# A change to a kernel

A Trainium2 kernel in raw Bass. Each change is traced through the code before it is run; then its result is given, and at the end why.

## The inputs

From the reference program:

~~~python
D_MODEL = 1024
BATCH = 1
SEQ = 256
DEPTH = 2
DEC_BATCH = 1
DEC_SEQ = 1024
PAST_LEN = 512
GRID_W = 64
HEAD_DIM = 64
NA_HEADS = 4
NA_KH = 8
NA_KW = 16
DIFF_HEADS = 4
DIFF_QK_DIM = 32
DIFF_V_DIM = 2 * DIFF_QK_DIM
FNET_GROUPS = 4
FNET_GROUP_DIM = 64
SWA_HEADS = 4
SWA_KV_HEADS = 2
SWA_WINDOW = 128
D_FF = 4 * D_MODEL
Q_BLOCK = 128
ROPE_BASE = 10000.0
NORM_EPS = 1e-6
NEG_INF = -1e30
NA_WIDTH = NA_HEADS * HEAD_DIM
DIFF_QK_WIDTH = DIFF_HEADS * 2 * DIFF_QK_DIM
DIFF_WIDTH = DIFF_HEADS * DIFF_V_DIM
FNET_WIDTH = FNET_GROUPS * FNET_GROUP_DIM
SWA_WIDTH = SWA_HEADS * HEAD_DIM
SWA_KV_WIDTH = SWA_KV_HEADS * HEAD_DIM
MIX_WIDTH = NA_WIDTH + DIFF_WIDTH + FNET_WIDTH + SWA_WIDTH
IN_WIDTH = 3 * NA_WIDTH + 2 * DIFF_QK_WIDTH + DIFF_WIDTH + FNET_WIDTH + SWA_WIDTH + 2 * SWA_KV_WIDTH
kernel_name = 'hybrid_diffusion_prefix_trunk_step'
~~~

The reference program's inputs, by name, type and shape:

~~~text
x_prompt: float32 [1, 256, 1024]
x_sample: float32 [1, 1024, 1024]
cache_na_k: float32 [1, 2, 512, 4, 64]
cache_na_v: float32 [1, 2, 512, 4, 64]
cache_diff_k: float32 [1, 2, 512, 4, 64]
cache_diff_v: float32 [1, 2, 512, 4, 64]
cache_swa_k: float32 [1, 2, 512, 2, 64]
cache_swa_v: float32 [1, 2, 512, 2, 64]
c: float32 [1, 1024]
c_ctx: float32 [1024]
w_ada: float32 [2, 1024, 6144]
b_ada: float32 [2, 6144]
norm1_g: float32 [2, 1024]
norm2_g: float32 [2, 1024]
w_in: float32 [2, 1024, 2304]
na_rpb: float32 [2, 4, 15, 31]
diff_lq1: float32 [2, 32]
diff_lk1: float32 [2, 32]
diff_lq2: float32 [2, 32]
diff_lk2: float32 [2, 32]
diff_subln_g: float32 [2, 64]
w_fourier: float32 [2, 256, 256]
swa_sink: float32 [2, 4]
w_out: float32 [2, 1024, 1024]
w_mlp1: float32 [2, 1024, 4096]
w_mlp2: float32 [2, 4096, 1024]
final_g: float32 [1024]
~~~

## The kernel

This version passes the check below. Parts that the changes do not touch are left out, as marked.

~~~python
import math
from collections import namedtuple
from contextlib import ExitStack
import numpy as np
import concourse.bass as bass
from concourse import mybir
F32 = mybir.dt.float32
F32R = mybir.dt.float32r
ALU = mybir.AluOpType
ACT = mybir.ActivationFunctionType
AX = mybir.AxisListType
P = 128
# ... lines 13 to 18 left out
GRID_W, NA_KH, NA_KW = 64, 8, 16
# ... lines 20 to 26 left out
CHUNKS = [(0, 512), (512, 512), (1024, 256)]
# ... lines 28 to 30 left out
QS = float(HD) ** -0.5
NU_IN, NU_OUT, NB = W_IN // UW, D // UW, D_FF // UW
U_LAYER = NU_IN + NU_OUT + 2 * NB
IN_UNITS = [("t", "A", "q"), ("t", "A", "k"), ("n", "na_v", 0), ("t", "B", "q"), ("t", "B", "k"), ("n", "df_v", 256),
            ("n", "fc", 512), ("t", "D", "q"), ("t", "D", "kv")]
BR, BC = 2 * NA_KH - 1, 2 * NA_KW - 1
# ... lines 37 to 63 left out
    for kind, d in enumerate((32, HD)):
# ... lines 65 to 94 left out
def table_col(t, row, key_side):
    d = 2 * t - row + NA_KH - 1 if key_side else row - 2 * t + NA_KH - 1
    return (d - 1) * GRID_W if at_edge(t) else INNER0 + (d - 3) * GRID_W
def attention_jobs():
    jobs = []
    for v, (kind, h2, s) in enumerate((("B", 0, 0), ("B", 0, 1), ("B", 1, 0), ("B", 1, 1),
# ... lines 101 to 104 left out
def row_pieces(kind, c):
# ... lines 106 to 108 left out
    for t in range(4):
        tt = 4 * c + t
        if kind == "B":
# ... lines 112 to 129 left out
def key_steps(kind, c):
# ... lines 131 to 133 left out
    for kt in range(LAT // P):
        if kind == "B":
# ... lines 136 to 150 left out
JOBS = attention_jobs()
NJ = len(JOBS)
def n_pieces(j):
    return len(row_pieces(JOBS[j][0], JOBS[j][3]))
def n_steps(j):
    return len(key_steps(JOBS[j][0], JOBS[j][3]))
PIECES = sum(n_pieces(j) for j in range(NJ))
STEPS = sum(n_steps(j) for j in range(NJ))
PIECE0 = [sum(n_pieces(i) for i in range(j)) for j in range(NJ + 1)]
STEP0 = [sum(n_steps(i) for i in range(j)) for j in range(NJ + 1)]
NV = NJ // NCH
ROW_LEAD, PIECE_LEAD, HEAD_LEAD = 2, 3, 4
SUM_SLOTS, SUM_LAG = 2, 2
def slots():
    out = []
    for j in range(NJ):
# ... lines 167 to 171 left out
FIRST_SLOT = [next(s for s in range(NS) if SLOTS[s][0] == j) for j in range(NJ)] + [NS]
SLOT_OF = {STEP0[j] + i: s for s, (j, steps) in enumerate(SLOTS) for i in steps}
def piece_slots():
    need = [0] * NS
    for j in range(NJ):
# ... lines 177 to 182 left out
    for v in range(2, NV):
        for s in range(FIRST_SLOT[(v - 1) * NCH] + HEAD_LEAD - (JOBS[v * NCH][0] != "B")):
# ... lines 185 to 189 left out
PIECE_JOB = [(j, p) for j in range(NJ) for p in range(n_pieces(j))]
STEP_JOB = [(j, i) for j in range(NJ) for i in range(n_steps(j))]
MAXIMA_AT = [next((s for s in range(NS) if PIECE0[j + 1] - 1 in SLOT_PIECES[s]), -1) for j in range(NJ)]
ROW_AT = [max(FIRST_SLOT[j] - ROW_LEAD, -1) for j in range(NJ)]
assert all(MAXIMA_AT[j] < ROW_AT[j] or ROW_AT[j] < 0 for j in range(NJ)) and len(set(ROW_AT)) == NJ
TAKE_AT = [FIRST_SLOT[j + 1] + 1 for j in range(NJ)]
def ring_turns():
    turns = []
    for s in range(-1, NS):
        if s in ROW_AT:
            turns.append(("row", ROW_AT.index(s)))
# ... lines 201 to 205 left out
def score_bank(what):
    return 2 + 2 * (TURN[what] % 2)
def sum_groups():
    gs = []
    for j, (kind, _, _, c, _) in enumerate(JOBS):
        n = n_steps(j)
        g = 2 * SUM_SLOTS if kind == "B" and c < 2 else n
# ... lines 213 to 226 left out
DEN_AT = [SUM_AT[SUM_LAST[j]] + 1 for j in range(NJ)]
def in_groups():
    gs = []
    caches = [dict(form="cache", kind=kind, row=rows, unit=-1, col=LAT, n=PAST, dst=("k", kind, rows))
              for kind, rows in (("A", 0), ("A", 128), ("B", 0), ("B", 128), ("D", 0))]
    def column(u, c, m):
        form, kind, what = IN_UNITS[u]
        c0, n = CHUNKS[c]
# ... lines 235 to 242 left out
        gs.append(dict(form="rope" if rope else "t", col=LAT + PAST if keys and c == 2 else c0, kind=kind,
                       scale=QS if (what == "q" and kind != "B") else 1.0, dst=(what[0], kind, m * P), **g))
# ... lines 245 to 250 left out
    for u, (form, kind, what) in enumerate(IN_UNITS):
# ... lines 252 to 314 left out
X_ALL = [max(X_OUT[x] for x in range(NX_IN) if x % 2 == s) for s in range(2)]
FKT = HALF // P
F_DMAS = 14
BIAS_PARTS = [[(a, 0, 1 - a, FULL_ROWS) for a in range(2)] + [(a, INNER0 + (a + w) * GRID_W, 3 + w, NA_KH) for a in range(2)]
              for w in range(2)]
STRIPS = [[(8, 49, 0, 1, NA_KW), (0, 8, 0, 0, NA_KW), (57, 7, 48, 0, NA_KW)],
          [(7, 49, 0, 1, NA_KW), (0, 7, 1, 1, 8), (56, 8, 49, 1, 8), (0, 16, 0, 0, 8), (48, 16, 56, 0, 8)]]
def check_strips():
    col = np.arange(GRID_W)
    cstart = np.clip(col - NA_KW // 2, 0, GRID_W - NA_KW)
    cmask = (col[None, :] >= cstart[:, None]) & (col[None, :] < cstart[:, None] + NA_KW)
    for mask, strips in ((cmask, STRIPS[0]), (cmask.T, STRIPS[1])):
        got = np.zeros_like(mask)
        for o, n, i, st, w in strips:
            for x in range(n):
                got[o + x, i + st * x:i + st * x + w] = True
        assert (got == mask).all()
check_strips()
ADDS = [(j, i) for j in range(NJ) for i, s in enumerate(key_steps(JOBS[j][0], JOBS[j][3])) if s[3] is not None]
ADD_INDEX = {ji: n for n, ji in enumerate(ADDS)}
NADD = len(ADDS)
ADD0 = [sum(1 for a in ADDS if a[0] < j) for j in range(NJ + 1)]
VALUES_OF = [0, 0, 1, 1, 2, 3, 4, 5]
VALUES_FIRST = [v == 0 or VALUES_OF[v] != VALUES_OF[v - 1] for v in range(NV)]
HEAD_DMAS = [0 if v == 0 else {"B": 12 + 2 * (v < 3), "A": 2, "D": 3}[JOBS[v * NCH][0]] for v in range(NV)]
HEAD_IN = [16 * sum(HEAD_DMAS[u] for u in range(v + 1) if u % 2 == v % 2) for v in range(NV)]
HEAD_ALL = [HEAD_IN[NV - 2], HEAD_IN[NV - 1]]
# ... lines 342 to 348 stand in the diff
SCALE_AT = {FIRST_SLOT[(v + 1) * NCH] + 8: v for v in range(NV - 1)}
PAIR_AT = {FIRST_SLOT[(v + 1) * NCH] + 9 + min(c, 1): v for v in PAIRS if v < NV - 1 for c in range(2)}
PAIR_CHUNKS = {s: ((0,) if s == FIRST_SLOT[(v + 1) * NCH] + 9 else (1, 2)) for s, v in PAIR_AT.items()}
A_TAB = 7 * 16
D_JOBS = [j for j in range(NJ) if JOBS[j][0] == "D"]
T_USES = [sum(1 for i in range(NT) if i % 2 == b) for b in range(2)]
B_STORED = [sum(1 for g in GROUPS if g.get("hi", -1) % 2 == b and 0 <= g.get("hi", -1) <=
                max(x["hi"] for x in GROUPS if "hi" in x and x["kind"] == "B")) for b in range(2)]
N_USES = [sum(1 for i in range(NN) if i % 2 == b) for b in range(2)]
R_USES = [sum(1 for i in range(NR) if i % 2 == b) for b in range(2)]
UNITS_AT = [(0, 1, 2, 3), (0, 1, 2, 3), (2, 0, 3, 1)]
OUT_GROUPS = [(c, u, m) for c in range(NCH) for u in UNITS_AT[c] for m in range(2)]
OUT_LAST = [2 * (NU_OUT * 2 + UNITS_AT[2].index(u) + 1) for u in range(NU_OUT)]
Q_LAYER = NU_OUT * NCH * 2 + NB * NCH * KT
M_LAYER = NB * NCH * 2
NORMS = 2 * DEPTH + 1
FT = KT * NCH
PHASES = 1
NX = 6 * D // NB
NXB = NX // P
TOE_FIRST, TOE_SECOND = 4 * 3 * 2, 4 * 2
TOE_DMAS = TOE_FIRST + TOE_SECOND
CACHE_AT = [g["i"] for g in GROUPS if g["form"] == "cache"]
U_GROUPS = [[g["i"] for g in GROUPS if g["unit"] == u] for u in range(NU_IN)]
LOAD_AT = [{U_GROUPS[u][0]: u + 2 for u in range(NU_IN - 2)} for _ in range(DEPTH)]
LO_AT = [{U_GROUPS[u][3]: u + 2 for u in range(NU_IN - 2)} for _ in range(DEPTH)]
for _t, _u, _at in ((LOAD_AT, 3, 10), (LOAD_AT, 4, U_GROUPS[2][2]), (LO_AT, 2, 9), (LO_AT, 3, U_GROUPS[2][1]),
# ... lines 376 to 385 left out
def trunk(nc, I, O):
    ctx = ExitStack()
    ctx.enter_context(nc.allow_non_contiguous_dma(reason="small vectors are laid over the partitions"))
    def sem(name):
        return ctx.enter_context(nc.semaphore(name))
# ... lines 391 to 401 left out
    def put(name, shape, dt=F32):
        ap, cur["c"] = at(name, shape, dt, cur["c"])
        cur["c"] = -(-cur["c"] // 32) * 32
        return ap
# ... lines 406 to 416 left out
    ident_r = put("ident_r", [P, P], F32R)
# ... lines 418 to 515 left out
    for s in range(NP_RING - 1):
        a, off = at(f"prob{s}", [P, 2, 512], F32, off)
        prob.append(a)
    w_f, off = at("w_f", [P, 2, 256], F32, off)
    assert off <= W0
    na_q, _ = at("na_q", [P, 2, TABLE], F32, W0)
    na_k, _ = at("na_k", [P, 2, TABLE], F32, W0 + 16384)
    first_q, first_k, first_mp = [], [], []
    for l in range(DEPTH):
        first_q.append([])
        first_k.append([])
        for x in range(2):
            a, off = at(f"first_q{l}{x}", [P, TOK], F32R, W0 + (36864 if x and l else (l + x) * 16384))
            b, _ = at(f"first_k{l}{x}", [P, KEYS], F32R, off)
            first_q[l].append(a)
            first_k[l].append(b)
        first_mp.append(at(f"first_mp{l}", [P, 2, 4, 4], F32, W0 + l * 16384 + 12288)[0])
    off = W0 + 36864
    o_b, off = at("o_b", [P, 2, TOK], F32, off)
    o_ad, off = at("o_ad", [P, TOK], F32, off)
    a, off = at("prob_last", [P, 2, 512], F32, off)
    prob.append(a)
    assert off <= C0
    cur["c"] = TMP
    swa_q, swa_k = put("swa_q", [P, 384]), put("swa_k", [P, 384])
    sink_rows = put("sink_rows", [P, 2, HD])
    sink_pair = put("sink_pair", [P, 2])
    sel_m = put("sel_m", [P, P], F32R)
# ... lines 544 to 549 stand in the diff
    o_raw = [put(f"o_raw{i}", [P, TOK]) for i in range(2)]
    rden = put("rden", [P, TOK])
    den_c, den_1, den_r = (put("den_c", [P, 2, TOK // P]), put("den_1", [P, 2, TOK // P]), put("den_r", [P, 2, TOK // P]))
    p_sink = put("p_sink", [P, 512])
    sn_t = [prob[x // 2][:, x % 2] for x in range(2 * NCH - 1)] + [p_sink]
    ao_hi = [put(f"ao_hi{i}", [P, 512], F32R) for i in range(NAO_RING)]
    ao_lo = [put(f"ao_lo{i}", [P, 512], F32R) for i in range(NAO_RING)]
    fin_xr = temps[1].xr
    y_nat, _ = at("y_nat", [P, TOK // P, D], F32, W0)
    bank = ctx.enter_context(nc.psum_tensor("bank", [P, 8, 512], F32))
    def scratch(name, shape):
        return nc.dram_tensor(name, shape, F32).ap()
    s_q = {k: scratch(f"s_q{k}", [2, 256, TOK]) for k in "ABD"}
    s_k = {k: scratch(f"s_k{k}", [2, 256 if k != "D" else P, KEYS]) for k in "ABD"}
    s_v = scratch("s_v", [TOK, 1024])
    s_o = scratch("s_o", [2, D, TOK])
    s_den, s_rden = scratch("s_den", [16, TOK]), scratch("s_rden", [16, TOK])
    s_ones = scratch("s_ones", [1, KEYS])
    s_toe = scratch("s_toe", [DEPTH, 4, 2, GRID_W, BR * GRID_W])
    toe_neg, toe_in = sem("toe_neg"), sem("toe_in")
    phase, ones_in = sem("phase"), sem("ones_in")
    seen = sem("seen")
    const_in = sem("const_in")
    xin = [sem(f"xin{i}") for i in range(NCH)]
    late_in, zeroed = sem("late_in"), sem("zeroed")
    cond_rdy, cond_e, cond_d = sem("cond_rdy"), sem("cond_e"), sem("cond_d")
    ada_in = [sem(f"ada_in{i}") for i in range(4)]
    ada_rows, ada_copied, ada_cols, ada_mods = sem("ada_rows"), sem("ada_copied"), sem("ada_cols"), sem("ada_mods")
    half_in, half_used = [sem(f"half_in{i}") for i in range(2)], [sem(f"half_used{i}") for i in range(2)]
    bcol_in = sem("bcol_in")
    nx_in, nx_mac, nx_sum, nx_mods = sem("nx_in"), sem("nx_mac"), sem("nx_sum"), sem("nx_mods")
    xt_full, xt_free = sem("xt_full"), sem("xt_free")
    small_in, small_rdy, mod_rdy = sem("small_in"), sem("small_rdy"), sem("mod_rdy")
    stage_full, whi_rdy, wlo_rdy, w_used = sem("stage_full"), sem("whi_rdy"), sem("wlo_rdy"), sem("w_used")
    n_acc = sem("n_acc")
    n_sq, n_squ, n_std, n_rs, n_t, n_hi, n_lo = (sem("n_sq"), sem("n_squ"), sem("n_std"), sem("n_rs"), sem("n_t"),
                                                 sem("n_hi"), sem("n_lo"))
    z_full = sem("z_full")
    zf_rdy, rp_full, rp_1, rp_2, zr_rdy, zhi_rdy, zlo_rdy = (sem("zf_rdy"), sem("rp_full"), sem("rp_1"), sem("rp_2"),
                                                             sem("zr_rdy"), sem("zhi_rdy"), sem("zlo_rdy"))
    z_out = [sem(f"z_out{i}") for i in range(2)]
    vn_rdy = sem("vn_rdy")
    zv_rdy, xn_rdy, xn_out = sem("zv_rdy"), sem("xn_rdy"), [sem(f"xn_out{i}") for i in range(2)]
    vn_out = [sem(f"vn_out{i}") for i in range(2)]
    rope_in = [sem(f"rope_in{i}") for i in range(2)]
    cache_in = sem("cache_in")
    f_in = sem("f_in")
    f_flip, f_fold = sem("f_flip"), sem("f_fold")
    f_gp, f_g, f_full, f_ev, f_o, f_hi, f_lo = (sem("f_gp"), sem("f_g"), sem("f_full"), sem("f_ev"), sem("f_o"), sem("f_hi"),
                                                sem("f_lo"))
    a_init, a_tab, identr_rdy = sem("a_init"), sem("a_tab"), sem("identr_rdy")
    head_in = [sem(f"head_in{i}") for i in range(2)]
# ... lines 602 to 609 stand in the diff
    den_out = [sem(f"den_out{i}") for i in range(2)]
    den_in, den_rdy, rden_out, rden_in = sem("den_in"), sem("den_rdy"), sem("rden_out"), sem("rden_in")
    ao_h, ao_l, o_diff = sem("ao_h"), sem("ao_l"), sem("o_diff")
    ao_out = [sem(f"ao_out{i}") for i in range(NAO_RING)]
    den_inv = sem("den_inv")
    sn_sq, sn_full, sn_std, sn_r, sn_o = sem("sn_sq"), sem("sn_full"), sem("sn_std"), sem("sn_r"), sem("sn_o")
    lam_d, lam_e = sem("lam_d"), sem("lam_e")
    o_in = [sem(f"o_in{i}") for i in range(NCH)]
    q_full, q_free = sem("q_full"), sem("q_free")
    p1_full, r_rdy, sqr_rdy, mhi_rdy, mlo_rdy = (sem("p1_full"), sem("r_rdy"), sem("sqr_rdy"), sem("mhi_rdy"),
                                                 sem("mlo_rdy"))
    y_full, y_ev, y_out = sem("y_full"), sem("y_ev"), sem("y_out")
    def pair_index(v, c):
        return (PAIRS.index(v) if v < NV - 1 else NAO // NCH - 1) * NCH + c
    def settle(e):
        e.sem_inc(seen, 1)
    def barrier(e, k):
        settle(e)
        e.drain().then_inc(phase, 1)
        e.wait_ge(phase, 5 * k)
        settle(e)
    def head_tiles(l, v):
        if v == 0:
            return tuple(zip(first_q[l], first_k[l]))
        return (q1[v % 2], k1[v % 2]), (q2[v % 2], k2[v % 2])
    def load_first(e, l, x):
        q, k = head_tiles(l, 0)[x]
        for row, pq, pk in ((0, 0, 0), (32, 1, 0), (64, 0, 1)):
            e.dma_start(q[row:row + 32].bitcast(F32), s_q["B"][pq, x * 64:x * 64 + 32]).then_inc(early_in[x], 16)
            e.dma_start(k[row:row + 32].bitcast(F32), s_k["B"][pk, x * 64:x * 64 + 32]).then_inc(early_in[x], 16)
        e.dma_start(k[96:97].bitcast(F32), ones_row(KEYS)).then_inc(early_in[x], 16)
    def load_head(e, l, v):
        kind, h2, half, _, _ = JOBS[v * NCH]
# ... lines 643 to 646 left out
        if kind == "B":
            for x, (q, k) in enumerate(head_tiles(l, v)):
                r0 = (2 * h2 + x) * 64 + half * 32
                for row, pq, pk in ((0, 0, 0), (32, 1, 0), (64, 0, 1)):
                    e.dma_start(q[row:row + 32].bitcast(F32), s_q["B"][pq, r0:r0 + 32]).then_inc(S, 16)
                    e.dma_start(k[row:row + 32].bitcast(F32), s_k["B"][pk, r0:r0 + 32]).then_inc(S, 16)
# ... lines 653 to 668 left out
    def load_values(e, l, v):
        kind, h2, _, _, _ = JOBS[v * NCH]
# ... lines 671 to 673 left out
        c0, n = {"A": (h2 * P, P), "B": (256 + h2 * P, P), "D": (896 + h2 * HD, HD)}[kind]
        cache = {"A": I["cache_na_v"], "B": I["cache_diff_v"], "D": I["cache_swa_v"]}[kind]
        heads = slice(h2, h2 + 1) if kind == "D" else slice(2 * h2, 2 * h2 + 2)
# ... lines 677 to 718 left out
    def acc0(nn, c):
        return ACC.index((nn, c)) * (KT - 1)
# ... lines 721 to 725 left out
        c0, n = CHUNKS[c]
# ... lines 727 to 730 left out
        c0, n = CHUNKS[c]
# ... lines 732 to 751 left out
    def root(act, nn, c):
# ... lines 753 to 755 left out
        act.activation(temps_of(nn).std[:, :n], bank[:, sum_bank(nn, c), :n], ACT.Sqrt, bias=eps_c, scale=1.0 / D
                       ).then_inc(n_std, 1)
    def upper_norm(act, nn, c, k):
        c0, n = CHUNKS[c]
# ... lines 760 to 778 left out
        c0, n = CHUNKS[c]
# ... lines 780 to 790 left out
        c0, n = CHUNKS[c]
# ... lines 792 to 812 left out
    def _(sp):
# ... lines 814 to 839 left out
        for l in range(DEPTH):
# ... lines 841 to 859 left out
            cache_src = {"A": I["cache_na_k"], "B": I["cache_diff_k"], "D": I["cache_swa_k"]}
            def store(g):
# ... lines 862 to 880 left out
                if g["form"] != "n":
                    s = g["hi"] % 2
                    sp.wait_ge(zlo_rdy, l * NT + g["hi"] + 1)
                    what, kind, row = g["dst"]
                    dst = (s_q if what == "q" else s_k)[kind]
                    for part, src in ((0, z_hi[s]), (1, z_lo[s])):
                        sp.dma_start(dst[part, row:row + P, g["col"]:g["col"] + g["n"]],
# ... lines 888 to 897 left out
            for g in GROUPS:
                if g["i"] == U_GROUPS[1][5] or g["i"] - 2 in CACHE_AT[:-1]:
                    x = CACHE_AT.index(g["i"] - 2) + 1 if g["i"] - 2 in CACHE_AT else 0
# ... lines 901 to 903 left out
                    sp.dma_start(cache_n, cache_src[b["kind"]][0, l].rearrange("(t p) h d -> p t (h d)", p=P)[
                        :, :, b["row"]:b["row"] + P]).then_inc(cache_in, 16)
# ... lines 906 to 911 left out
                if g["form"] == "rope":
# ... lines 913 to 920 left out
                    kd = 0 if g["kind"] == "B" else 1
# ... lines 922 to 964 left out
            def denominators_out(j):
                c0, n = CHUNKS[JOBS[j][3]]
                v = JOBS[j][4]
                sp.wait_ge(den_ev, l * NJ + j + 1)
# ... lines 969 to 971 left out
            def denominators_in(v):
                for b in range(2):
                    sp.wait_ge(den_out[b], 32 * (l * NJ // 2 + len([j for j in range((v + 1) * NCH) if j % 2 == b])))
# ... lines 975 to 985 left out
            def store_out(kind, h2, c):
# ... lines 987 to 989 left out
                r0 = {"A": 0, "B": 256, "D": 768}[kind] + h2 * P
# ... lines 991 to 1001 left out
            for v in range(NV):
                kind, h2 = JOBS[v * NCH][:2]
                if kind == "D" and h2 == 0:
                    sp.wait_ge(s1_max, l * 2 * PIECES + 2 * PIECE0[v * NCH])
# ... lines 1006 to 1021 left out
                if v == NV - 1:
                    sp.wait_ge(s1_max, l * 2 * PIECES + 2 * PIECE0[v * NCH])
# ... lines 1024 to 1043 left out
                if v - 1 in PAIRS:
                    for cc in range(NCH):
                        store_out(JOBS[(v - 1) * NCH][0], JOBS[(v - 1) * NCH][1], cc)
                denominators_out(v * NCH + 1)
            denominators_out(NJ - 1)
            denominators_in(NV - 1)
            store_out("B", 0, 0)
            reciprocals(NV - 1)
            for x in range(1, 2 * NCH):
                store_out("B", x % 2, x // 2)
            for cc in range(NCH):
                store_out(JOBS[NJ - 1][0], JOBS[NJ - 1][1], cc)
# ... lines 1056 to 1095 left out
        sp.wait_ge(y_out, (TOK // P) * 16)
    SMALL0, SMALL = 0, 8
    @block.gpsimd
    def _(pool):
        pool.sem_inc(mhi_rdy, CREDIT)
        pool.sem_inc(rp_2, CREDIT)
        for l in range(DEPTH):
            if l == 0:
                pool.wait_ge(xt_full, FT)
                hi_unit(pool, l, 0, 0, None)
                hi_unit(pool, l, 1, 1, None)
            def turned(g):
                r = g["ri"]
                pool.wait_ge(zf_rdy, l * NR + r + 1)
                pool.wait_ge(rope_in[r % 2], l * R_USES[r % 2] * 16 + (r // 2 + 1) * 16)
                pool.wait_ge(zr_rdy, l * NR + r + 1)
                pool.tensor_tensor(rp2[r % 2], zf[r % 2], rope_t[r % 2][:, 0], ALU.mult).then_inc(rp_2, 1)
            for g in GROUPS:
                if g["i"] and GROUPS[g["i"] - 1]["form"] == "rope":
                    turned(GROUPS[g["i"] - 1])
                if g.get("first_of_unit") and g["unit"] + 2 < NU_IN:
                    u = g["unit"] + 2
                    if l == 0 and u == 2:
                        pool.wait_ge(half_used[1], NADA - NADA1)
                    elif u == 2:
                        pool.wait_ge(n_lo, l * (2 * NCH * KT) + (NCH * KT + CREDIT))
                    hi_unit(pool, l, u, unit_slot(u, l), unit_prev(u))
# ... lines 1123 to 1131 stand in the diff
                pool.wait_ge(rden_in, (l * NV + v + 1) * 32)
                if kind != "B":
                    done = sum(1 for p in PAIRS if p < v) * NCH
                    if done:
                        pool.wait_ge(ao_h, l * NAO + done)
                        pool.wait_ge(ao_l, l * NAO + done)
                    settle(pool)
                    pool.tensor_tensor(o_ad, raw, rden, ALU.mult).then_inc(o_mul, 1)
                elif half == 0:
                    pool.tensor_tensor(o_b[:, h2], raw, rden, ALU.mult).then_inc(o_mul, 1)
                else:
                    pool.wait_ge(o_mul, l * NV + v)
                    settle(pool)
                    pool.tensor_tensor(raw, raw, rden, ALU.mult).then_inc(o_diff, 1)
                    pool.wait_ge(o_diff, l * 2 + h2 + 1)
                    pool.tensor_tensor(o_b[:, h2], o_b[:, h2], raw, ALU.add).then_inc(o_mul, 1)
            def add_step(s):
                j, i = STEP_JOB[s]
                _, q0, n, _ = key_steps(JOBS[j][0], JOBS[j][3])[i]
                g = SUM_OF[s]
                total = acc[g % 2][:, :, q0:q0 + n]
                pool.wait_ge(p_rdy, l * STEPS + s + 1)
                if opens_sum(s - 1):
                    if g >= 2:
                        pool.wait_ge(den_full, l * NSUM + g - 1)
                    pool.tensor_tensor(total, prob[(s - 1) % NP_RING][:, :, :n], prob[s % NP_RING][:, :, :n], ALU.add
                                       ).then_inc(p_add, 1)
# ... lines 1159 to 1161 left out
            for s in range(STEPS):
                if SLOT_OF[s] in SCALE_AT and s == STEP0[SLOTS[SLOT_OF[s]][0]] + SLOTS[SLOT_OF[s]][1][0]:
                    scale(SCALE_AT[SLOT_OF[s]])
                if not opens_sum(s):
                    add_step(s)
            scale(NV - 1)
# ... lines 1168 to 1229 left out
    def _(act):
# ... lines 1231 to 1234 left out
        act.activation(cond_t[:, 0], cond, ACT.Exp, scale=-1.0).then_inc(cond_e, 1)
        def expand(l, h, r, strip):
            row = BR * GRID_W
# ... lines 1238 to 1240 left out
            dst = bass.AP(tensor=s_toe.tensor, offset=((l * 4 + h) * 2 + r) * GRID_W * row + o * row + i,
                          ap=[[GRID_W, BR], [row + st, n], [1, w]])
            act.dma_start(dst, src).then_inc(toe_in, 16)
        def copy_rows(n):
# ... lines 1245 to 1249 left out
            act.activation(m_row[0:98, n % 4], bank[0:98, 2 + n % 2 if n < NADA1 else 7, :], ACT.Copy).then_inc(ada_copied, 1)
# ... lines 1251 to 1261 left out
        for l in range(DEPTH):
            def upper(g, src):
# ... lines 1264 to 1266 left out
                act.activation(z_hi[s][:, :g["n"]], src[:, :g["n"]], ACT.Copy, scale=g.get("scale", 1.0)
                               if g["form"] != "rope" else 1.0).then_inc(zhi_rdy, 1)
            def evacuate(g):
                act.wait_ge(z_full, l * NG + g["i"] + 1)
                src = bank[:, g["i"] % 4]
                if "turn" in g:
                    act.activation(zv[g["xi"] % 2][:, g["turn"]:g["turn"] + g["n"]], src[:, :g["n"]], ACT.Copy
# ... lines 1274 to 1276 left out
                elif g["form"] == "rope":
# ... lines 1278 to 1280 left out
                    act.activation(zf[r % 2], src, ACT.Copy, scale=g["scale"]).then_inc(zf_rdy, 1)
                elif g["form"] == "x":
# ... lines 1283 to 1285 left out
                    act.activation(xn[x % 2], src, ACT.Copy).then_inc(xn_rdy, 1)
                elif g["form"] == "n":
# ... lines 1288 to 1290 left out
                    act.activation(vn[s], src[:, :UW], ACT.Copy).then_inc(vn_rdy, 1)
# ... lines 1292 to 1297 left out
                for k in range(KT):
                    upper_norm(act, 0, 0, k)
            for k in range(KT):
                upper_norm(act, l * 2, 1, k)
            for g in GROUPS:
                if g["i"] == 4:
                    if l:
                        root(act, l * 2, 2)
                    for k in range(KT):
                        upper_norm(act, l * 2, 2, k)
                evacuate(g)
                if l == 0 and g["i"] - 1 in ADA_AT:
                    copy_rows(ADA_AT[g["i"] - 1])
                if 2 <= g["i"] < 6:
                    h = g["i"] - 2
                    act.dma_start(s_toe[l, h].rearrange("r c x -> (r c) x"), I["k_neg"]).then_inc(toe_neg, 16)
                x = g["i"] - 8
                if x == 0:
                    act.wait_ge(toe_neg, (l + 1) * 4 * 16)
                if 0 <= x < len(first):
                    expand(*first[x])
                x -= len(first) + 8
                if x == 0:
                    act.wait_ge(toe_in, (l * TOE_DMAS + TOE_FIRST) * 16)
                if 0 <= x < len(second):
                    expand(*second[x])
            barrier(act, l * PHASES + 1)
# ... lines 1325 to 1340 stand in the diff
                si = STEP0[j] + i
                out = prob[si % NP_RING][:, :, :n]
                if tab is None:
                    if si >= NP_RING:
                        act.wait_ge(pv_done, l * STEPS + si - NP_RING + 1)
                        act.wait_ge(p_add, l * NADDED + ADDED[si - NP_RING])
                        settle(act)
                    act.wait_ge(s2_full, l * STEPS + si + 1)
                    b = score_bank(("step", si))
                    src = bank[:, b:b + 2, :n]
                else:
                    act.wait_ge(s2_add, l * NADD + ADD_INDEX[(j, i)] + 1)
                    src = out
                act.activation(out, src, ACT.Exp, scale=FS if kind == "B" else 1.0).then_inc(p_rdy, 1)
            def sink_row(j):
                _, h2, _, c, v = JOBS[j]
                n = CHUNKS[c][1]
                x = D_JOBS.index(j)
                if x:
# ... lines 1360 to 1366 stand in the diff
                s = idx % NAO_RING
                if idx >= NAO_RING:
                    act.wait_ge(ao_out[s], l * (NAO // NAO_RING) * 32 + (idx // NAO_RING) * 32)
                act.activation(ao_hi[s][:, :n], src, ACT.Copy).then_inc(ao_h, 1)
            def upper_pair(v, c):
                c0, n = CHUNKS[c]
                act.wait_ge(o_mul, l * NV + v + 1)
                upper_out(pair_index(v, c), o_ad[:, c0:c0 + n], n)
            def take(j):
                c0, n = CHUNKS[JOBS[j][3]]
                v = JOBS[j][4]
                act.wait_ge(pv_done, l * STEPS + STEP0[j + 1])
                if v >= 2:
                    act.wait_ge(o_mul, l * NV + v - 1)
                act.activation(o_raw[v % 2][:, c0:c0 + n], bank[:, 6, :n], ACT.Copy).then_inc(o_free, 1)
            def take_sum(j):
                n = CHUNKS[JOBS[j][3]][1]
                act.wait_ge(den_full, l * NSUM + SUM_LAST[j] + 1)
                if j >= 2:
# ... lines 1386 to 1391 stand in the diff
                if s in DEN_AT:
                    j = DEN_AT.index(s)
                    take_sum(j)
                    if j + 1 in D_JOBS:
                        sink_row(j + 1)
                if s in ROW_AT:
                    max_row(ROW_AT.index(s))
# ... lines 1399 to 1404 stand in the diff
            act.wait_ge(p_add, (l + 1) * NADDED)
            settle(act)
            for x in range(2 * NCH):
                c, h2 = divmod(x, 2)
                c0, n = CHUNKS[c]
                act.wait_ge(pv_done, (l + 1) * STEPS)
                act.activation(sn_t[x][:, :n], o_b[:, h2, c0:c0 + n], ACT.Square).then_inc(sn_sq, 1)
            for x in range(2 * NCH):
                n = CHUNKS[x // 2][1]
                act.wait_ge(sn_full, l * 6 + x + 1)
                act.activation(sn_t[x][:, :n], bank[:, x % 2, :n], ACT.Sqrt, bias=eps_c, scale=1.0 / HD).then_inc(sn_std, 1)
            def transformed(x):
                act.wait_ge(f_full, l * 7 + x + 1)
                act.activation(f_ab[x][:, 0:HALF], bank[:, 2 + x], ACT.Copy).then_inc(f_ev, 1)
            def upper_sub(x):
                n = CHUNKS[x // 2][1]
                act.wait_ge(sn_o, l * 6 + x + 1)
                upper_out(NAO - NCH * 3 + x, sn_t[x][:, :n], n)
            def upper_fourier(c):
                c0, n = CHUNKS[c]
                for m in range(2):
                    act.wait_ge(f_o, (l * NCH + c) * 2 + m + 1)
                    act.activation(h_hi[:, 4 + m, c0:c0 + n], bank[:, (0 if c == 1 else 6) + m, :n], ACT.Copy).then_inc(f_hi, 1)
            for x in range(3):
                upper_sub(x)
                transformed(x)
            transformed(3)
            for m in range(2):
                act.wait_ge(f_full, l * 7 + 4 + m + 1)
                act.activation(f_col[:, m:m + 1], bank[:, m, 0:1], ACT.Copy).then_inc(f_ev, 1)
# ... lines 1435 to 1439 left out
            for x in range(4):
                act.wait_ge(f_full, l * 7 + 7)
                act.activation(f_ab[x][:, HALF:HALF + SEQ], bank[:, 2 + x, :SEQ], ACT.Copy).then_inc(f_ev, 1)
# ... lines 1443 to 1473 left out
            def row(i):
# ... lines 1475 to 1477 left out
                act.activation(y_nat[:, 4 * c:4 * c + n // P, k * P:(k + 1) * P],
                               bank[:, i % 4, :n].rearrange("p (t f) -> p t f", f=P), ACT.Copy).then_inc(y_ev, 1)
# ... lines 1480 to 1489 left out
            for k in range(KT):
                square(2, k)
                if last:
                    row(k)
# ... lines 1494 to 1496 left out
            if last:
                for i in range(KT, NCH * KT):
                    if i == KT + 4:
                        root(act, nn, 2)
                    row(i)
    @block.vector
    def _(dve):
# ... lines 1504 to 1518 left out
        dve.tensor_copy(ident_r, ident).then_inc(identr_rdy, 1)
# ... lines 1520 to 1535 left out
        for l in range(DEPTH):
# ... lines 1537 to 1567 left out
            def lower(g, src, scale):
# ... lines 1569 to 1571 left out
                dve.scalar_tensor_tensor(out=z_lo[s][:, :n], in0=src[:, :n], scalar=scale, in1=z_hi[s][:, :n].bitcast(F32),
                                         op0=ALU.mult, op1=ALU.subtract).then_inc(zlo_rdy, 1)
            def evacuate(g):
                if g["form"] in ("t", "cache"):
                    lower(g, bank[:, g["i"] % 4], g.get("scale", 1.0))
# ... lines 1577 to 1594 left out
            for g in GROUPS:
# ... lines 1596 to 1615 left out
                for p, x in EARLY_AT.get(g["i"], ()):
                    n = EARLY.index((p, x))
                    t, y = row_pieces("B", 0)[p][:2]
                    dve.wait_ge(s1_full, l * 2 * PIECES + n + 1)
                    dve.tensor_reduce(first_mp[l][:, x, t, y:y + 1], bank[:, 6 + n % 2], AX.X, ALU.max).then_inc(s1_max, 1)
# ... lines 1621 to 1623 left out
            def piece(j, p):
                kind, h2, _, c, v = JOBS[j]
# ... lines 1626 to 1628 left out
                if p == 0 and j >= 2:
                    dve.wait_ge(m_col, l * NJ + j - 1)
# ... lines 1631 to 1637 left out
                for x in range(2):
                    dve.wait_ge(s1_full, l * 2 * PIECES + 2 * g0 + x + 1)
                    src = bank[:, x, :n]
                    if tab is None:
                        dve.tensor_reduce(mp[j % 2][:, x, t, y:y + 1], src, AX.X, ALU.max).then_inc(s1_max, 1)
                    else:
                        table = na_q[:, x, tab:tab + n] if kind == "A" else swa_q[:, tab:tab + n]
                        dve.tensor_tensor_reduce(src, src, table, 1.0, 3.0 * NEG, ALU.add, ALU.max,
                                                 mp[j % 2][:, x, t, y:y + 1]).then_inc(s1_max, 1)
            def maxima(j):
                kind, _, _, c, _ = JOBS[j]
                dve.wait_ge(s1_max, l * 2 * PIECES + 2 * PIECE0[j + 1])
                if j >= 2:
                    dve.wait_ge(m_rowp, l * NJ + j - 1)
                src = mp[j % 2] if j else first_mp[l]
                for t0, t1, np_ in tile_runs(kind, c):
                    most = dve.tensor_reduce(mcol[j % 2][:, :, t0:t1], src[:, :, t0:t1, 0:np_ + (kind == "D")], AX.X, ALU.max)
                most.then_inc(m_col, 1)
            def add_bias(j, i):
                kind, h2, _, c, _ = JOBS[j]
                _, q0, n, tab = key_steps(kind, c)[i]
                si = STEP0[j] + i
                b, out = score_bank(("step", si)), prob[si % NP_RING]
# ... lines 1661 to 1673 left out
            def invert(v):
# ... lines 1675 to 1677 left out
                if JOBS[v * NCH][2] == 0:
                    dve.reciprocal(den_r, den_c).then_inc(den_rdy, 1)
                else:
                    dve.reciprocal(den_1, den_c).then_inc(den_inv, 1)
                    dve.wait_ge(den_inv, l * 2 + JOBS[v * NCH][1] + 1)
# ... lines 1683 to 1865 left out
    def _(pe):
# ... lines 1867 to 1921 left out
        for l in range(DEPTH):
            def in_group(g):
# ... lines 1924 to 1938 left out
                if g["form"] == "cache":
                    pe.wait_ge(cache_in, l * 80 + (CACHE_AT.index(i) + 1) * 16)
# ... lines 1941 to 1956 left out
                for k in range(KT):
                    if g["form"] == "n":
                        t = slice(g["t"] * P, (g["t"] + 1) * P)
                        w = slice(k * UW, (k + 1) * UW)
                        x, mm = three(out, h_hi[:, k, t], h_lo[:, k, t], w_hi[s][:, w], w_lo[s][:, w], k == 0, k == KT - 1)
                    else:
                        w = slice(k * UW + g["m"] * P, k * UW + (g["m"] + 1) * P)
                        c0, n = CHUNKS[g["c"]]
                        t = slice(c0, c0 + n)
# ... lines 1966 to 1969 left out
            def swapped(g):
# ... lines 1971 to 1973 left out
                pe.matmul(bank[:, 4 + r % 2], swap[:, 0 if g["kind"] == "B" else 1], zf[r % 2], start=True, stop=True
# ... lines 1975 to 1985 left out
            for g in GROUPS:
# ... lines 1987 to 2001 left out
                for p, x in EARLY_AT.get(g["i"], ()):
                    n = EARLY.index((p, x))
                    t, _, key0, _, _ = row_pieces("B", 0)[p]
                    q, k = head_tiles(l, 0)[x]
                    if p == 0:
                        pe.wait_ge(early_in[x], (l + 1) * EARLY_DMAS * 16)
                    if n >= 2:
                        pe.wait_ge(s1_max, l * 2 * PIECES + n - 1)
                    pe.matmul(bank[:, 6 + n % 2], q[0:96, t * P:(t + 1) * P], k[0:96, key0:key0 + 512], start=True, stop=True
                              ).then_inc(s1_full, 1)
            barrier(pe, l * PHASES + 1)
            def piece(j, p):
                kind, _, _, c, v = JOBS[j]
                t, _, key0, n, _ = row_pieces(kind, c)[p]
                b = v % 2
                if c == 0 and p == 0:
                    pe.wait_ge(head_in[b], l * HEAD_ALL[b] + HEAD_IN[v])
                q0 = CHUNKS[c][0] + t * P
                g = PIECE0[j] + p
                for x in range(2):
                    if g > FIRST_PIECES:
                        pe.wait_ge(s1_max, l * 2 * PIECES + 2 * g + x - 1)
                    if kind == "B":
                        q, k = head_tiles(l, v)[x]
                        rows = slice(0, 96)
                    else:
                        q, k, rows = q1[b], k1[b], slice(64 * x, 64 * x + 64)
                    pe.matmul(bank[:, x, :n], q[rows, q0:q0 + P], k[rows, key0:key0 + n], start=True, stop=True
                              ).then_inc(s1_full, 1)
            def bank_free(what):
                n = TURN[what]
                if n < 2:
# ... lines 2034 to 2062 stand in the diff
                s0 = score_bank(("step", si))
                out = [bank[:, s0 + x, :n] for x in range(2)]
                bank_free(("step", si))
                if kind == "B":
                    for x in range(2):
                        q, k = head_tiles(l, v)[x]
                        mm = pe.matmul(out[x], k[0:97, ks], q[0:97, qs], start=True, stop=True)
                    mm.then_inc(s2_full, 1)
                    return
                for y, (k, q) in enumerate(((k1[b], q1[b]), (k1[b], q2[b]), (k2[b], q1[b]))):
                    for x in range(2):
                        rows = slice(64 * x, 64 * x + 64)
                        pe.matmul(out[x], k[rows, ks], q[rows, qs], start=(y == 0), stop=False)
                for x in range(2):
                    rows = slice(64 * x, 64 * x + 64)
                    mm = pe.matmul(out[x], sel_m[rows], m_neg[j % 3][rows, q0:q0 + n], start=False, stop=True)
                mm.then_inc(s2_full, 1)
            def values(j, i):
                kind, _, _, c, v = JOBS[j]
                steps = key_steps(kind, c)
                key0, q0, n, _ = steps[i]
                si = STEP0[j] + i
                if i == 0 and j:
                    pe.wait_ge(o_free, l * NJ + j)
                pe.wait_ge(p_rdy, l * STEPS + si + 1)
                for x in range(2):
                    f = slice(0, HD) if kind == "D" else slice(x * HD, (x + 1) * HD)
                    mm = pe.matmul(bank[64 * x:64 * x + 64, 6, q0:q0 + n], vv[VALUES_OF[v] % 2][:, key0 // P, f],
                                   prob[si % NP_RING][:, x, :n], start=(i == 0), stop=(i == len(steps) - 1))
                mm.then_inc(pv_done, 1)
            def sums(g):
                j, i0, i1 = SUMS[g]
                kind, _, _, c, _ = JOBS[j]
# ... lines 2096 to 2098 left out
                if first and j:
                    pe.wait_ge(den_ev, l * NJ + j)
                if kind == "D":
                    pe.wait_ge(sink_p, l * len(D_JOBS) + D_JOBS.index(j) + 1)
# ... lines 2103 to 2110 left out
            for s in range(NS + SUM_LAG):
                if s < NS:
# ... lines 2113 to 2116 left out
                    if s in ROW_AT:
                        max_row(ROW_AT.index(s))
# ... lines 2119 to 2125 left out
                if s in SUM_AT:
                    sums(SUM_AT.index(s))
            pe.wait_ge(s1_max, (l + 1) * 2 * PIECES)
            settle(pe)
            pe.wait_ge(den_ev, (l + 1) * NJ)
# ... lines 2131 to 2145 left out
            pe.wait_ge(o_free, (l + 1) * NJ)
            pe.wait_ge(f_fold, (l + 1) * 8)
            for m in range(2):
                f = slice(m * P, (m + 1) * P)
# ... lines 2150 to 2157 left out
            for m in range(2):
                f = slice(m * P, (m + 1) * P)
# ... lines 2160 to 2189 left out
            for q, (c, u, m) in enumerate(OUT_GROUPS):
# ... lines 2191 to 2198 left out
                for k in range(KT):
                    w = slice(k * UW + m * P, k * UW + (m + 1) * P)
# ... lines 2201 to 2211 left out
            def row(i):
# ... lines 2213 to 2219 left out
            def block_(b, bb):
                def up(c):
# ... lines 2222 to 2226 left out
                    for m in range(2):
# ... lines 2228 to 2230 left out
                        for k in range(KT):
                            w = slice(k * UW + m * P, k * UW + (m + 1) * P)
# ... lines 2233 to 2237 left out
                def down(c):
# ... lines 2239 to 2243 left out
                    for k in range(KT):
                        q = b * (NCH * KT) + (NU_OUT * NCH * 2 + c * KT + k)
                        pe.wait_ge(q_free, l * Q_LAYER + q + 3 - down_free(b, c, k))
                        for f in range(2):
                            w = slice(f * D + k * P, f * D + (k + 1) * P)
# ... lines 2249 to 2253 left out
                        if b == NB - 1 and c == 2:
# ... lines 2255 to 2257 left out
                            if l + 1 == DEPTH:
                                if k == 0:
                                    pe.wait_ge(r_rdy, (l + 1) * M_LAYER + 4)
                                row(k)
# ... lines 2262 to 2273 left out
            if l + 1 == DEPTH:
                for i in range(KT, NCH * KT):
                    if i == KT + 4:
                        sum_all(pe, 2 * DEPTH, 2)
                    row(i)
# ... lines 2279 to 2291 left out
    I = {n: nc.dram_tensor("in_" + n, a.shape, F32, kind="ExternalInput").ap() for n, a in arrays.items()}
# ... lines 2293 to 2296 left out
~~~

## The check

Each version is built for the chip and then run in the instruction-level simulator with its race detector on. The run must end, and the outputs must be finite and agree with the reference within bounds. A version can fail by a data race, a semaphore race, a deadlock, NaN or inf, wrong values, a read of memory that it has not written, or a refusal by the build. The simulator fills memory that was never written with NaN and refuses most reads of bytes that still belong to an earlier tile. The race detector takes semaphore waits and drains, with what follows from them, as order. Queue order serves between TensorE's matmuls and transposes, except in the row-tile case below; on another engine it does not order a compute instruction's write after an earlier compute instruction's read, whatever the distance. It also counts as data races, when nothing orders them, two engines on one PSUM bank and 32-partition quadrant, reads included; two matmuls from different row tiles of one tiling mode into one bank and quadrant; and two Pool instructions in which different Q7 cores both read or both write the same 16 partitions, the cores being counted from each operand's start partition. A wait on an engine's compute instruction covers its earlier compute instructions. Most reads of SBUF or PSUM bytes last written under another tensor's name are refused, padding included.

## Change 1, to the kernel above

~~~diff
--- before.py
+++ after.py
@@ -342,7 +342,8 @@
 REST_DMAS = [{"B": 0, "A": 2, "D": 3}[JOBS[v * NCH][0]] + 3 * VALUES_FIRST[v] for v in range(NV)]
 REST_IN = [16 * sum(REST_DMAS[u] for u in range(v + 1) if u % 2 == v % 2) for v in range(NV)]
 REST_ALL = [REST_IN[NV - 2], REST_IN[NV - 1]]
-M_ROW0 = [2 * j for j in range(NJ + 1)]
+M_ROWS = [32 * (j // 3 + 1) for j in range(NJ)]
+LAYER_ROWS = 32 * NJ // 3
 PAIRS = [v for v in range(NV) if JOBS[v * NCH][0] != "B"]
 NAO, NAO_RING = (len(PAIRS) + 2) * NCH, 2
 RECIP_AT = {FIRST_SLOT[(v + 1) * NCH] + 6: v for v in range(NV - 1)}
@@ -544,6 +545,7 @@
     mp = [put(f"mp{i}", [P, 2, 4, 4]) for i in range(2)]
     mcol = [put(f"mcol{i}", [P, 2, 4], F32R) for i in range(2)]
     m_neg = [put(f"m_neg{i}", [P, 512], F32R) for i in range(3)]
+    row_sb = [put(f"row_sb{i}", [8, P], F32R) for i in range(3)]
     den_sb = [put(f"den_sb{i}", [P, 512]) for i in range(2)]
     f_col = put("f_col", [P, 2])
     g_neg, _ = at("g_neg", [P, 2, 256], F32, cur["c"])
@@ -602,8 +604,9 @@
     rest_in = [sem(f"rest_in{i}") for i in range(2)]
     bq_in, bk_in = sem("bq_in"), sem("bk_in")
     b_init = sem("b_init")
+    row_ev = sem("row_ev")
     early_in = [sem(f"early_in{i}") for i in range(2)]
-    s1_full, s1_max, m_col, m_rowp, m_rdy = sem("s1_full"), sem("s1_max"), sem("m_col"), sem("m_rowp"), sem("m_rdy")
+    s1_full, s1_max, m_col, m_rowp, m_rdy = sem("s1_full"), sem("s1_max"), sem("m_col"), sem("m_rowp"), [sem(f"m_rdy{i}") for i in range(3)]
     s2_full, s2_add, p_rdy, pv_done = sem("s2_full"), sem("s2_add"), sem("p_rdy"), sem("pv_done")
     sink_p, o_mul, o_free = sem("sink_p"), sem("o_mul"), sem("o_free")
     p_add, den_full, den_ev = sem("p_add"), sem("den_full"), sem("den_ev")
@@ -1123,9 +1126,12 @@
             barrier(pool, l * PHASES + 1)
             pool.memset(sel_m.bitcast(F32), 0.0).then_inc(a_init, 1)
             for x in range(2):
-                pool.wait_ge(a_init, l * 3 + 1 + x)
+                pool.wait_ge(a_init, l * 6 + 1 + x)
                 pool.memset(sel_m[64 * x:64 * x + 1].bitcast(F32), 1.0).then_inc(a_init, 1)
-            pool.wait_ge(a_init, l * 3 + 3)
+            for i in range(3):
+                pool.wait_ge(a_init, l * 6 + 3 + i)
+                pool.memset(m_neg[i].bitcast(F32), 0.0).then_inc(a_init, 1)
+            pool.wait_ge(a_init, l * 6 + 6)
             def scale(v):
                 kind, h2, half, _, _ = JOBS[v * NCH]
                 raw = o_raw[v % 2]
@@ -1325,16 +1331,18 @@
             act.wait_ge(lam_d, l * 5 + 2)
             act.activation(lam_s[:, 2:4], lam_s[:, 0:2], ACT.Exp).then_inc(lam_e, 1)
             def max_row(j):
+                act.wait_ge(m_rowp, l * NJ + j + 1)
+                if j >= 3:
+                    act.wait_ge(m_rdy[j % 3], l * LAYER_ROWS + M_ROWS[j - 3])
+                act.activation(row_sb[j % 3], bank[0:8, score_bank(("row", j)), 0:P], ACT.Copy, scale=-1.0).then_inc(row_ev, 1)
+            def send_row(j):
                 kind, _, _, c, v = JOBS[j]
                 c0, n = CHUNKS[c]
-                b = score_bank(("row", j))
-                act.wait_ge(m_rowp, l * NJ + j + 1)
+                act.wait_ge(row_ev, l * NJ + j + 1)
                 for x, (q, _) in enumerate(head_tiles(l, v)):
-                    if kind == "B":
-                        act.activation(q[96:97, c0:c0 + n], bank[96:97, b + x, :n], ACT.Copy, scale=-1.0).then_inc(m_rdy, 1)
-                    else:
-                        rows = slice(64 * x, 64 * x + 64)
-                        act.activation(m_neg[j % 3][rows, :n], bank[rows, b + x, :n], ACT.Copy, scale=-1.0).then_inc(m_rdy, 1)
+                    out = q[96:97, c0:c0 + n] if kind == "B" else m_neg[j % 3][64 * x:64 * x + 1, :n]
+                    act.dma_start(out.bitcast(F32).rearrange("a (t p) -> a t p", p=P),
+                                  row_sb[j % 3][4 * x:4 * x + n // P].bitcast(F32)).then_inc(m_rdy[j % 3], 16)
             def exponentials(j, i):
                 kind = JOBS[j][0]
                 _, _, n, tab = key_steps(kind, JOBS[j][3])[i]
@@ -1360,7 +1368,7 @@
                     act.wait_ge(den_full, l * NSUM + SUM_LAST[D_JOBS[x - 1]] + 1)
                 else:
                     act.wait_ge(a_tab, (l + 1) * A_TAB)
-                act.wait_ge(m_rdy, l * M_ROW0[NJ] + M_ROW0[j + 1])
+                act.wait_ge(m_rdy[j % 3], l * LAYER_ROWS + M_ROWS[j])
                 act.activation(p_sink[:, :n], m_neg[j % 3][:, :n].bitcast(F32), ACT.Exp, bias=sink_pair[:, h2:h2 + 1]
                                ).then_inc(sink_p, 1)
             def upper_out(idx, src, n):
@@ -1386,6 +1394,7 @@
                     act.wait_ge(den_out[j % 2], 32 * (l * NJ // 2 + j // 2))
                 act.activation(den_sb[j % 2][:, :n], bank[:, 7, :n], ACT.Copy).then_inc(den_ev, 1)
             max_row(0)
+            send_row(0)
             for s in range(NS + SUM_LAG + 1):
                 if s in TAKE_AT:
                     take(TAKE_AT.index(s))
@@ -1399,6 +1408,8 @@
                 if s < NS:
                     for i in SLOTS[s][1]:
                         exponentials(SLOTS[s][0], i)
+                if s in ROW_AT:
+                    send_row(ROW_AT.index(s))
                 if s in PAIR_AT:
                     for c in PAIR_CHUNKS[s]:
                         upper_pair(PAIR_AT[s], c)
@@ -2034,29 +2045,26 @@
                     return
                 form, x = RING[n - 2]
                 if form == "row":
-                    pe.wait_ge(m_rdy, l * M_ROW0[NJ] + M_ROW0[x + 1])
+                    pe.wait_ge(row_ev, l * NJ + x + 1)
                 elif STEP_JOB[x] in ADD_INDEX:
                     pe.wait_ge(s2_add, l * NADD + ADD_INDEX[STEP_JOB[x]] + 1)
                 else:
                     pe.wait_ge(p_rdy, l * STEPS + x + 1)
             def max_row(j):
-                c, b = JOBS[j][3], score_bank(("row", j))
+                b = score_bank(("row", j))
                 pe.wait_ge(m_col, l * NJ + j + 1)
                 bank_free(("row", j))
-                for t in range(CHUNKS[c][1] // P):
-                    for x in range(2):
-                        mm = pe.matmul(bank[:, b + x, t * P:(t + 1) * P], mcol[j % 2][:, x, t:t + 1].to_broadcast([P, P]),
-                                       ident_r, start=True, stop=True)
+                mm = pe.matmul(bank[0:8, b, 0:P], mcol[j % 2].rearrange("p x t -> p (x t)"), ident_r, start=True, stop=True)
                 mm.then_inc(m_rowp, 1)
             def scores(j, i):
                 kind, _, _, c, v = JOBS[j]
                 key0, q0, n, _ = key_steps(kind, c)[i]
                 si, b = STEP0[j] + i, v % 2
                 if i == 0:
-                    pe.wait_ge(m_rdy, l * M_ROW0[NJ] + M_ROW0[j + 1])
+                    pe.wait_ge(m_rdy[j % 3], l * LAYER_ROWS + M_ROWS[j])
                     pe.wait_ge(rest_in[b], l * REST_ALL[b] + REST_IN[v])
                     if kind != "B":
-                        pe.wait_ge(a_init, (l + 1) * 3)
+                        pe.wait_ge(a_init, (l + 1) * 6)
                     settle(pe)
                 qs = slice(CHUNKS[c][0] + q0, CHUNKS[c][0] + q0 + n)
                 ks = slice(key0, key0 + P)
~~~

### Trace

1. The diff, hunk by hunk.
 - Constants: `M_ROW0` goes; `M_ROWS[j] = 32*(j//3+1)` and `LAYER_ROWS = 32*NJ//3` come.
 - SBUF: three `row_sb` tiles, [8, 128] F32R, stand after `m_neg` and shift later `put` tiles.
 - Semaphores: `row_ev` is new; `m_rdy` becomes a list of three.
 - Pool: zeroes `m_neg[0..2]`; `a_init` gets 6 per layer, not 3.
 - Activation: `max_row` copies 8 rows of 128 to `row_sb`; the new `send_row` DMAs them to row 96 of q, or to rows 0 and 64 of `m_neg`.
 - `sink_row` takes the new wait; `send_row(0)` precedes the loop and the others follow a slot's exponentials.
 - PE: `bank_free` takes `row_ev`; `max_row` is one matmul into `bank[0:8, b, 0:P]`; `scores` takes the new `m_rdy` and `a_init` counts.

2. Is the new matmul right? `mcol[j % 2]` is [128, 2, 4], flattened to a stationary [128, 8]; `ident_r` is moving [128, 128]. Out[m, f] = mcol[f, m], with m = 4x + t. The output has 8 partitions and 128 fp32 columns (512 bytes), within one bank. Negated, row 4x + t holds the maxima of query tile t, head x. `send_row` reads rows 4x to 4x + n/128 and lays t outer, p inner, so column t*128 + p gets query p of tile t. For n = 512 that is rows 0..3 and 4..7; for n = 256 it is 0..1 and 4..5. The values match the old broadcast rows.

3. For chunk 2 only t = 0, 1 of `mcol` are fresh; are t = 2, 3 ever unwritten? With three chunks per value, j = 0 (c = 0) fills all four of `mcol[0]`, j = 1 (c = 1) all of `mcol[1]`, and j = 2 leaves old finite data under the same name in t = 2, 3. Those become output rows 2, 3, 6, 7, which are not sent. A stationary column affects its own output row alone. The rewrite by `maxima(j)` waits `m_rowp >= l*NJ + j - 1`, the matmul of j - 2. This closes.

4. Operand legality. The activation reads PSUM partitions 0..7 and writes SBUF partitions 0..7, which is allowed. The DMA takes four partitions from row 4 on the source side; on the destination it has partition dim 1, then steps of 128 elements inside the row, so no later dim steps partitions. Both sides are bitcast to F32, so there is no cast on an Activation-queue DMA. The shapes are [1, t, 128] against [t, 128], equal in elements; the Trainium skill does not say whether the builder wants equal ranks. That is a small open risk.

5. Counts on `m_rdy`. Each job adds two DMAs times 16 = 32 to `m_rdy[j%3]`. NV = 8 (the length of `VALUES_OF`) and NJ = 24: j = 0 waits 32, j = 12 waits 160, j = 23 waits 256 = `LAYER_ROWS`. Layer 1 starts at 256 + 32. Can increments of j + 3 fill a wait for j? The Trainium skill's DMA page warns of two DMAs in flight on one semaphore. Before `row_sb` is reused, Activation waits `M_ROWS[j - 3]`, for j = 3 the value 32, and `send_row(3)` comes later. So all 32 of j = 0 have landed before the next 32 start. In layer 1, j < 3 has no such wait, but PE waited the counts of j = 21..23 before its scores and the phase barrier orders the rest. No mixed increments.

6. `row_sb` as DMA source: the activation increments `row_ev` and `send_row` waits `l*NJ + j + 1` on it. The DMA is therefore ordered behind its producer by a completion, not by queue order.

7. Does the DMA overwrite a row still being read? For `m_neg[j%3]` the earlier readers are PE scores of j - 3 and `sink_row(j - 3)`. PE `max_row(j)` comes later in PE order, and Activation waited `m_rowp` for it, which covers earlier PE reads. `sink_row(j - 3)` is an older activation, covered by the wait on `row_ev`. Row 96 of q1/q2 for v and v - 2 is covered by the same `m_rowp` wait. Head and table loads into those bytes need the scores finished, and the scores follow `m_rdy`; the exact SP waits are in left-out lines.

8. Pool memset against the DMA into `m_neg`, first at j = 12: `send_row` does not wait `a_init`. Is there another chain? Pool waits `a_init >= l*6 + 6` before any `add_step` or `scale`. `exponentials` for B steps with si >= NP_RING wait `p_add`, and `take` for v >= 2 waits `o_mul`. Those are Pool increments made after the memsets complete, and they come on Activation before ROW_AT[12]. Ordered.

9. `a_init` arithmetic: sel_m memset 1, two ones 2 and 3, three m_neg memsets 4, 5, 6. Waits are 1, 2, then 3, 4, 5, then 6. PE waits (l + 1)*6. No printed wait on the old 3 remains.

10. Contents of `m_neg` outside rows 0 and 64. `sel_m` is zero except rows 0 and 64, so the scores' closing matmul takes those rows times 1 and the rest 0 times 0, finite because of the memset. `p_sink` now holds exp(sink) in the other rows where it held exp(sink - max). Its matmul is left out; a one-hot lhsT gives the same, an averaging one would not. `sink_rows`, [P, 2, HD], suits a selector, but its filling is not printed. This stays a residual risk.

11. Does the moved send deadlock? `send_row(j)` follows the exponentials of slot FIRST_SLOT[j] - 2, while PE wants `m_rdy` at slot FIRST_SLOT[j]. PE's score there already waits in `bank_free` for a ring turn two back, of slot FIRST_SLOT[j] - 2 or later (on `p_rdy` only where that turn is a step not in `ADD_INDEX`), and the `values` of slot FIRST_SLOT[j] - 2, which wait `p_rdy` for its exponentials, come earlier on PE. The new dependence asks for nothing later. `bank_free` of the turn after next waits `row_ev`, made in `max_row` before the slot's exponentials, as the old `m_rdy` was. `max_row(j)`'s wait on j - 3 refers to DMAs long issued. `sink_row(j + 1)` runs at DEN_AT[j], after the last slot of j, hence after its send. Job 0 is sent before the loop. No cycle.

12. PSUM: the row uses bank b, quadrant 0 alone; the read ends with `row_ev`, on which the reusing turn waits. Closed.

13. Space and early memset. `row_sb` adds 3*512 = 1536 bytes per partition; the total cannot be formed from the printed lines. Pool now writes 6 KiB of `m_neg` right after the barrier, much earlier than the old first write at j = 12. Earlier tenants of TMP used by engines are drained by the barrier; whether a last store DMA still reads there depends on left-out SP waits.

14. Forecast. Every printed hazard closes. The riskiest new access is the DMA into `m_neg` after Pool's memset, closed by `act.wait_ge(p_add, ...)` behind Pool's `a_init` wait. Residual doubts are the hidden sink matmul, the DMA shapes and the tile shift. A pass is expected.

Verdict before the run: it passes the check (chance of passing: 75 in 100).

### Result

The version passed the check.

## Why change 1 passed

A near version failed with a semaphore race:

~~~text
SemaphoreRace: PE (I-18245) waits for semaphore $195 m_rdy >= 96, which can be met by Activation (I-4945) (incremented it to 80), Activation (I-4946) (incremented it to 96) and also by Activation (I-4961) (incremented it to 112), Activation (I-4962) (incremented it to 128): on hardware the wait may pass after either.
~~~

From that version to this one:

~~~diff
--- before.py
+++ after.py
@@ -343,5 +343,6 @@
 REST_IN = [16 * sum(REST_DMAS[u] for u in range(v + 1) if u % 2 == v % 2) for v in range(NV)]
 REST_ALL = [REST_IN[NV - 2], REST_IN[NV - 1]]
-M_ROW0 = [32 * j for j in range(NJ + 1)]
+M_ROWS = [32 * (j // 3 + 1) for j in range(NJ)]
+LAYER_ROWS = 32 * NJ // 3
 PAIRS = [v for v in range(NV) if JOBS[v * NCH][0] != "B"]
 NAO, NAO_RING = (len(PAIRS) + 2) * NCH, 2
@@ -606,5 +607,5 @@
     row_ev = sem("row_ev")
     early_in = [sem(f"early_in{i}") for i in range(2)]
-    s1_full, s1_max, m_col, m_rowp, m_rdy = sem("s1_full"), sem("s1_max"), sem("m_col"), sem("m_rowp"), sem("m_rdy")
+    s1_full, s1_max, m_col, m_rowp, m_rdy = sem("s1_full"), sem("s1_max"), sem("m_col"), sem("m_rowp"), [sem(f"m_rdy{i}") for i in range(3)]
     s2_full, s2_add, p_rdy, pv_done = sem("s2_full"), sem("s2_add"), sem("p_rdy"), sem("pv_done")
     sink_p, o_mul, o_free = sem("sink_p"), sem("o_mul"), sem("o_free")
@@ -1333,5 +1334,5 @@
                 act.wait_ge(m_rowp, l * NJ + j + 1)
                 if j >= 3:
-                    act.wait_ge(m_rdy, l * M_ROW0[NJ] + M_ROW0[j - 2])
+                    act.wait_ge(m_rdy[j % 3], l * LAYER_ROWS + M_ROWS[j - 3])
                 act.activation(row_sb[j % 3], bank[0:8, score_bank(("row", j)), 0:P], ACT.Copy, scale=-1.0).then_inc(row_ev, 1)
             def send_row(j):
@@ -1342,5 +1343,5 @@
                     out = q[96:97, c0:c0 + n] if kind == "B" else m_neg[j % 3][64 * x:64 * x + 1, :n]
                     act.dma_start(out.bitcast(F32).rearrange("a (t p) -> a t p", p=P),
-                                  row_sb[j % 3][4 * x:4 * x + n // P].bitcast(F32)).then_inc(m_rdy, 16)
+                                  row_sb[j % 3][4 * x:4 * x + n // P].bitcast(F32)).then_inc(m_rdy[j % 3], 16)
             def exponentials(j, i):
                 kind = JOBS[j][0]
@@ -1368,5 +1369,5 @@
                 else:
                     act.wait_ge(a_tab, (l + 1) * A_TAB)
-                act.wait_ge(m_rdy, l * M_ROW0[NJ] + M_ROW0[j + 1])
+                act.wait_ge(m_rdy[j % 3], l * LAYER_ROWS + M_ROWS[j])
                 act.activation(p_sink[:, :n], m_neg[j % 3][:, :n].bitcast(F32), ACT.Exp, bias=sink_pair[:, h2:h2 + 1]
                                ).then_inc(sink_p, 1)
@@ -2061,5 +2062,5 @@
                 si, b = STEP0[j] + i, v % 2
                 if i == 0:
-                    pe.wait_ge(m_rdy, l * M_ROW0[NJ] + M_ROW0[j + 1])
+                    pe.wait_ge(m_rdy[j % 3], l * LAYER_ROWS + M_ROWS[j])
                     pe.wait_ge(rest_in[b], l * REST_ALL[b] + REST_IN[v])
                     if kind != "B":
~~~

The easiest place to break is the completion count of the row DMAs. `send_row` issues two per job, and `max_row` waits only for the sends of j - 3 before it reuses `row_sb[j % 3]`, so sends of neighbouring jobs may be in flight together.

The near version counted them all on one `m_rdy`. Its PE wait of 96 is `M_ROW0[3]`, for job 2. The message names the increments to 80 and 96, likely job 2's two DMAs, and those to 112 and 128, likely job 3's. Before job 3 the old wait asked only for `M_ROW0[1]` = 32, so job 3's completions could fill the count while job 2's row was still landing.

Here the jobs have `m_rdy[2]` and `m_rdy[0]`. On one semaphore the next sender is j + 3, and `act.wait_ge(m_rdy[j % 3], l * LAYER_ROWS + M_ROWS[j - 3])` requires all 32 of the previous send first. In layer 1 the first three jobs lack that wait, but PE had waited for the totals of 256 before its scores, and the barrier follows.

The message shows the case and the Trainium skill's DMA page gives the rule: two DMAs in flight on one semaphore can meet a wait meant for the first alone; the page's advice is one semaphore per in-flight slot.

The trace in hindsight. The forecast was right. Step 5 decided it: 32 per job on `m_rdy[j%3]`, waits of 32, 160 and 256 for j = 0, 12 and 23, and no overlap on one semaphore. The last step nevertheless ranked the DMA after Pool's memset as riskiest, not this count.

The pass settles for the checker the open doubts on the DMA shapes, the hidden sink matmul, the tile shift and the space. Steps 7, 10 and 13 rested partly on left-out lines, and step 11's claim about the ring turn two back rests on the unprinted part of `ring_turns`. Chip behaviour: not run.

To carry over. When a compute increment is replaced by DMA completions, count how many DMAs may be in flight on each semaphore. Check that the next sender on the same semaphore is ordered after the previous one's full count or after the wait for it.
